# A change to a kernel

A Trainium2 kernel in Tile for eight cores. Each change is traced through the code before it is run; then its result is given, and at the end why.

## The inputs

From the reference program:

~~~python
D_MODEL = 2048
BATCH = 1
SEQ = 256
DEPTH = 1
GRID_W = 64
CTX_LEN = 256
N_HEADS_ATTN = 16
HEAD_DIM = 64
D_ATTN = N_HEADS_ATTN * HEAD_DIM
D_MIX = D_MODEL
D_CONV = D_MIX - D_ATTN
N_CONV_GROUPS = 16
CONV_WIDTH = 3
WIN_H = 8
WIN_W = 16
ROW_BLOCK = 2
D_FF = 5632
ROPE_BASE = 10000.0
EPS = 1e-6
N_MOD = 9
SPLITS = (D_ATTN, 2 * D_ATTN, 3 * D_ATTN, 3 * D_ATTN + D_CONV, 3 * D_ATTN + 2 * D_CONV)
D_IN = 3 * D_ATTN + 3 * D_CONV
kernel_name = "hybrid_na_shortconv_macaron_dit_layer"
_drawn_inputs = setup_float32
def setup_float32(seed: int = 0) -> dict:
    key = jax.random.key(0)
    ks = jax.random.split(key, 24)
    f32 = jnp.float32
    L, D = DEPTH, D_MODEL
    def nrm(k, shape, s):
        return jax.random.normal(k, shape, f32) * s
    def gain(k, shape):
        return 1.0 + 0.05 * jax.random.normal(k, shape, f32)
    return {
        "x": nrm(ks[0], (BATCH, SEQ, D), 1.0),
        "c": nrm(ks[1], (BATCH, D), 1.0),
        "ctx": nrm(ks[2], (BATCH, CTX_LEN, D), 1.0),
        "c_ctx": nrm(ks[3], (D,), 1.0),
        "w_ada": nrm(ks[4], (L, D, N_MOD * D), 0.5 * D ** -0.5),
        "b_ada": nrm(ks[5], (L, N_MOD * D), 0.02),
        "ff1_norm": gain(ks[6], (L, D)),
        "ff1_w_in": nrm(ks[7], (L, D, 2 * D_FF), D ** -0.5),
        "ff1_w_out": nrm(ks[8], (L, D_FF, D), D_FF ** -0.5),
        "mix_norm": gain(ks[9], (L, D)),
        "w_in": nrm(ks[10], (L, D, D_IN), D ** -0.5),
        "q_norm": gain(ks[11], (L, HEAD_DIM)),
        "k_norm": gain(ks[12], (L, HEAD_DIM)),
        "rpb": nrm(ks[13], (L, N_HEADS_ATTN, 2 * WIN_H - 1, 2 * WIN_W - 1), 0.1),
        "conv_w": nrm(ks[14], (L, CONV_WIDTH, D_CONV), CONV_WIDTH ** -0.5),
        "conv_b": nrm(ks[15], (L, D_CONV), 0.02),
        "out_norm_attn": gain(ks[16], (L, D_ATTN)),
        "out_norm_conv": gain(ks[17], (L, D_CONV)),
        "w_out": nrm(ks[18], (L, D_MIX, D), D_MIX ** -0.5),
        "ff2_norm": gain(ks[19], (L, D)),
        "ff2_w_in": nrm(ks[20], (L, D, 2 * D_FF), D ** -0.5),
        "ff2_w_out": nrm(ks[21], (L, D_FF, D), D_FF ** -0.5),
    }
def setup_float32(seed=0):
    import zlib
    import numpy as np
    out = dict(_drawn_inputs(seed))
    spreads = {}
    factors = {'ff1_norm': 7.116,
     'mix_norm': 2.911,
     'q_norm': 8.0,
     'k_norm': 8.0,
     'rpb': 40.716,
     'conv_b': 64.0,
     'out_norm_attn': 25.79,
     'out_norm_conv': 25.75,
     'ff2_norm': 8.0}
    for name, (base, spread) in spreads.items():
        noise = np.random.default_rng([zlib.crc32(name.encode()), seed]).standard_normal(out[name].shape)
        drawn = base * np.exp(spread * noise) if base else spread * noise
        out[name] = __import__('jax').numpy.asarray(drawn.astype(out[name].dtype))
    for name, factor in factors.items():
        out[name] = (out[name] * factor).astype(out[name].dtype)
    return out
def setup_inputs():
    return {k: jnp.asarray(v).astype(jnp.bfloat16) for k, v in setup_float32(0).items()}
~~~

## The kernel

This version passes the check below. Parts that the changes do not touch are left out, as marked.

~~~python
import numpy as np
import ml_dtypes
import concourse.bass as bass
import concourse.tile as tile
from concourse import mybir
BF = mybir.dt.bfloat16
F32 = mybir.dt.float32
F16 = mybir.dt.float16
HS = 2.0 ** -6
ALU = mybir.AluOpType
ACT = mybir.ActivationFunctionType
AX = mybir.AxisListType
GROUPS = [list(range(8))]
D = 2048
# ... lines 15 to 28 left out
def _tables():
# ... lines 30 to 35 left out
    rope = np.stack([np.tile(cs.T, (2, 1)), np.tile(sn.T, (2, 1))], 1).astype(np.float32)
    qc = np.arange(64)
    st = np.clip(qc - 8, 0, 48)
    kc = np.arange(64)
    ok = (kc[None] >= st[:, None]) & (kc[None] < st[:, None] + 16)
# ... lines 41 to 48 left out
    return np.ascontiguousarray(rope.reshape(128, 512)), cst, eye
def kernel(tc, ins, outs):
# ... lines 51 to 58 left out
    with (
        tc.sbuf_pool(name="cst", bufs=1) as cp,
        tc.sbuf_pool(name="wts", bufs=1) as wp,
        tc.sbuf_pool(name="act", bufs=1) as ap,
        tc.psum_pool(name="ps", bufs=1) as pp,
        tc.manual_schedule(engines={ET.PE, ET.SP, ET.Pool, ET.DVE, ET.Activation}),
    ):
        def T(shape, dt=F32, name=None, tag=None, pool=ap, **kw):
# ... lines 67 to 75 stand in the diff
        def bulk(out, in_, depth=None, after=None):
            depth = depth or DEPTH[0]
            i = nc.sync.dma_start(out=out, in_=in_)
            if len(hist) >= depth:
                tc.add_manual_dep(i.ins, hist[-depth].ins.name, SYNC, reason="throttle")
            if after is not None:
                tc.add_manual_dep(i.ins, after.ins.name, SYNC, reason="throttle")
            hist.append(i)
            return i
        cs_raw = T([128, 2, 16], BF, "cs_raw")
        nc.scalar.dma_start(out=cs_raw[:, 0, :], in_=ins["c"][0].rearrange("(p k) -> p k", k=16))
        nc.scalar.dma_start(out=cs_raw[:, 1, :], in_=ins["c_ctx"].rearrange("(p k) -> p k", k=16))
        xt = [T([128, 2048], BF, f"xt{i}", tag=f"tok{i}") for i in range(2)]
        for i in range(2):
            nc.scalar.dma_start(out=xt[i][:], in_=ins["x"][0, i * 128:(i + 1) * 128, :])
        cbf = T([128, 768], BF, "cbf", pool=cp)
# ... lines 92 to 96 left out
        par = T([32, 128], BF, "par", pool=cp)
        rows = [("ff1_norm", 0, 2), ("mix_norm", 2, 2), ("ff2_norm", 4, 2), ("out_norm_attn", 6, 1), ("out_norm_conv", 7, 1), ("conv_b", 11, 1)]
# ... lines 99 to 102 left out
        def load_ada(j, after=None):
            t = wp.tile([128, 16, 256], BF, name=f"ada{j}", tag=ADA_SLOT[j])
# ... lines 105 to 112 left out
        for nm, r0, n in rows:
            nc.gpsimd.dma_start(out=par[r0:r0 + n, :], in_=ins[nm][0].rearrange("(r q) -> r q", q=128))
        nc.gpsimd.dma_start(out=par[8:11, :], in_=ins["conv_w"][0])
        eyf = T([128, 128], F32, "eyf", pool=cp)
        nc.gpsimd.dma_start(out=eyf[:], in_=eyef[:, :])
        w1v = ins["ff1_w_in"][0].rearrange("(k p) (s c) -> p k s c", p=128, s=2)
        w2v = ins["ff2_w_in"][0].rearrange("(k p) (s c) -> p k s c", p=128, s=2)
        def load_ffin(v, nm, ks, ts, after=None):
            for k in ks:
                t = wp.tile([128, 2, 704], BF, name=f"{nm}{k}", tag=f"ffin{k}")
                bulk(t[:], v[:, k, :, bass.ds(pid * 704, 704)], after=after)
                after = None
                ts.append(t)
        w1 = []
        load_ffin(w1v, "w1_", range(4), w1)
        w1o = [wp.tile([128, 2, 2048], BF, name=f"w1o{i}", tag=f"wq{i}") for i in (2,)]
        nc.vector.memset(w1o[0][64:128, 1, :], 0.0)
        ones = T([128, 128], BF, "ones", pool=cp)
# ... lines 131 to 133 left out
        ident16 = T([128, 128], F16, "ident16", pool=cp)
        nc.vector.tensor_copy(ident16[:], ident)
        perm16 = T([128, 128], F16, "perm16", pool=cp)
        nc.vector.tensor_copy(perm16[:], cbf[:, 512:640])
        csv = T([128, 16, 2], F16, "csv", pool=cp)
# ... lines 139 to 141 left out
        def rsqrt(dst, src, scale, bias, shape, nm):
            m = shape[1]
            x = T(shape, F32, f"rqx{nm}")
            y = T(shape, F32, f"rqy{nm}")
            t = T(shape, F32, f"rqt{nm}")
            nc.vector.tensor_scalar(x[:], src, 256.0 * scale, 256.0 * bias, ALU.mult, ALU.add)
            nc.vector.tensor_scalar(t[:].bitcast(I32), x[:].bitcast(I32), 1, None, ALU.logical_shift_right)
            nc.vector.tensor_scalar(y[:].bitcast(I32), t[:].bitcast(I32), -1, 0x5F3759DF, ALU.mult, ALU.add)
            for off in (-3.0, -12.0):
                o = dst if off == -12.0 else y[:]
                if m <= 2:
                    for c in range(m):
                        nc.vector.scalar_tensor_tensor(t[:, c:c + 1], y[:, c:c + 1], y[:, c:c + 1], x[:, c:c + 1], ALU.mult, ALU.mult)
                else:
                    nc.vector.tensor_tensor(t[:], y[:], y[:], ALU.mult)
                    nc.vector.tensor_tensor(t[:], t[:], x[:], ALU.mult)
                nc.vector.scalar_tensor_tensor(o, t[:], off, y[:], ALU.add, ALU.mult)
        def norm_a(i, t, nm):
            ss = T([128, 1], F32, f"{nm}ss{i}")
            junk = T([128, 2048], BF, f"junk{nm}{i}", tag="snd0")
            nc.scalar.activation(junk[:], t[:], ACT.Square, accum_out=ss[:])
            rs = T([128, 1], F32, f"{nm}rs{i}")
            rsqrt(rs[:], ss[:], 1.0 / D, EPS, [128, 1], f"{nm}{i}")
            nc.vector.tensor_scalar(t[:].bitcast(F16), t[:], rs[:], None, ALU.mult)
        def norm_b(xT, i, t):
            t16 = t[:].bitcast(F16)
            for g in range(2):
                ps = PS([128, 8, 128], F16)
# ... lines 170 to 172 left out
                (nc.vector.tensor_copy if g else nc.scalar.copy)(xT[:, g * 8:(g + 1) * 8, i * 128:(i + 1) * 128], ps[:])
        xnT = T([128, 16, 256], F16, "xnT")
# ... lines 175 to 180 left out
        pt = T([128, 32], F32, "pt", pool=cp)
# ... lines 182 to 193 left out
        def ada_scale(j, grow, dst, mul=1.0):
            ps = ada_mm(j)
            t = T([128, 2, 2], F32, f"adat{j}")
            nc.vector.tensor_tensor(t[:], ps[:], bias2(j, pb1), ALU.add)
            g = pt[:, grow:grow + 2].unsqueeze(2).to_broadcast([128, 2, 2])
            if mul != 1.0:
                nc.vector.scalar_tensor_tensor(dst, t[:], float(mul), g, ALU.mult, ALU.mult)
            else:
                nc.vector.tensor_tensor(dst, t[:], g, ALU.mult)
# ... lines 203 to 205 left out
        def ada_gate(j, dst, mul):
            ps = ada_mm(j)
            nc.vector.tensor_tensor(dst, ps[:], bias2(j), ALU.add)
            if mul != 1.0:
                nc.vector.tensor_scalar(dst, dst, mul, None, ALU.mult)
        def ag(out, in_, pat, stream=None, extra=()):
            pairs = [(out, in_, pat)] + list(extra)
            with tc.collective(replica_groups=GROUPS, shared_outs=[o for o, _, _ in pairs], sems=1, stream=stream) as cc:
# ... lines 214 to 217 left out
                cc.wait_inc(recv, n, acquire=[o for o, _, _ in pairs])
        def ag2(out, in_, out2, in2, mid=None):
            with tc.collective(replica_groups=GROUPS, shared_outs=[out, out2], sems=2) as cc:
                r0, r1 = cc.sems
                n0 = cc.remote_dma_broadcast_einops(out, in_, remote_sem=r0, repeat="R p f -> S p R f")
                if mid:
                    mid()
                n1 = cc.remote_dma_broadcast_einops(out2, in2, remote_sem=r1, repeat="R p f -> S p R f")
                cc.wait_inc(r0, n0, acquire=[out])
                cc.wait_inc(r1, n1, acquire=[out2])
        def a2a(out, in_, stream=None):
            with tc.collective(replica_groups=GROUPS, shared_outs=[out], sems=1, stream=stream) as cc:
                (recv,) = cc.sems
                n = cc.remote_dma_broadcast_einops(out, in_, remote_sem=recv, rearrange="R p S f -> S p R f")
# ... lines 232 to 243 left out
        rope = T([128, 2, 256], F16, "rope", pool=cp)
        nc.gpsimd.dma_start(out=rope[:].rearrange("p a b -> p (a b)"), in_=ropet[:, :])
        qkg = T([128, 2], BF, "qkg", pool=cp)
        for j, nm in enumerate(("q_norm", "k_norm")):
            for hh in range(2):
                nc.gpsimd.dma_start(out=qkg[hh * 64:(hh + 1) * 64, j:j + 1], in_=ins[nm][0].rearrange("(p o) -> p o", o=1))
        bias = T([128, 2, 2, 256], BF, "bias", pool=cp)
        rp = ins["rpb"]
        for qt in range(2):
# ... lines 253 to 266 left out
        hidx = T([128, 6, 256], F16, "hidx")
        hidc = T([128, 6, 256], F16, "hidc")
        nc.vector.memset(hidx[64:128, 5, :], 0.0)
        nc.vector.memset(hidc[64:128, 5, :], 0.0)
        def silu_to(src, n, nm, p=128):
# ... lines 272 to 278 left out
        nbank[0] = 0
        banks = [PS([128, 512], F32) for _ in range(6)]
# ... lines 281 to 292 left out
        csd = T([128, 2, 256], BF, "csd")
# ... lines 294 to 302 left out
        wo = wp.tile([128, 16, 256], BF, name="wo", tag="wo")
# ... lines 304 to 327 left out
        nbank[0] = 0
# ... lines 329 to 336 left out
        class FFIn:
            def __init__(self, w, h, n, nm):
                self.w, self.h, self.n, self.nm = w, h, n, nm
                ps = PS([128, n], F32)
# ... lines 341 to 344 left out
            def pair(self, i, dst, dst5):
                n = self.n
                ps = PS([128, 2, n], F32)
                for s in range(2):
                    for k in range(16):
                        nc.tensor.matmul(ps[:, s, :], lhsT=lhs_in(self.w, k, 5 * s + i), rhs=self.h(k), start=(k == 0), stop=(k == 15))
                s = silu_to(ps[:, 0, :], n, f"sil{i % 2}")
                swiglu(dst, s, self.prev, ps[0:64, 1, :])
                self.prev = ps[64:128, 1, :]
                if i == 4:
                    swiglu(dst5, self.s5, self.prev, None)
# ... lines 356 to 359 left out
        for i in range(5):
            ffc.pair(i, hidc[:, i, :], hidc[:, 5, :])
            if i == 0:
                ada_gate(2, gate1[:], 0.5 / HS)
            elif i == 1:
                ada_scale(4, 2, g2[:], HS)
# ... lines 366 to 369 left out
        class FF2In:
            def __init__(self, w, h, n, nm):
                self.w, self.h, self.n, self.nm = w, h, n, nm
                ps = PS([128, n + 1], F32)
# ... lines 374 to 376 left out
            def begin(self, rb):
                n, self.rb, ps = self.n, rb, self.ps0
                bi = T([128, 1], F32, f"ffb5{self.nm}")
                nc.scalar.copy(bi[:], ps[:, n:n + 1])
                t = T([128, n], F32, f"fft5{self.nm}", tag="cgs")
                nc.vector.tensor_tensor(t[:], ps[:, 0:n], rb, ALU.mult)
                self.prev = (t[64:128], bi[64:128])
                self.s5 = T([128, n], F32, f"s5{self.nm}", tag=f"s5{self.nm[-1]}")
                nc.scalar.activation(self.s5[0:64], t[0:64], ACT.Silu, bias=bi[0:64], scale=1.0)
            def pair(self, i):
                n = self.n
                ps = PS([128, 2, n + 1], F32)
                for s in range(2):
                    for k in range(16):
                        nc.tensor.matmul(ps[:, s, :], lhsT=lhs_in(self.w, k, 5 * s + i), rhs=self.h[:, k, 0:n + 1], start=(k == 0), stop=(k == 15))
                return ps
            def finish(self, i, ps, dst, dst5):
                n = self.n
                bi = T([128, 2], F32, f"ffb{i % 3}")
                nc.scalar.copy(bi[:], ps[:, :, n])
                t = T([128, 2, n], F32, f"fft{i % 3}", tag=("ta0", "tb0", "tc0")[i % 3])
                nc.vector.tensor_tensor(t[:], ps[:, :, 0:n], self.rb.unsqueeze(1).to_broadcast([128, 2, n]), ALU.mult)
                s = T([128, n], F32, f"sil{i % 3}h", tag=f"sil{i % 2}")
                nc.scalar.activation(s[:], t[:, 0, :], ACT.Silu, bias=bi[:, 0:1], scale=1.0)
                nc.vector.scalar_tensor_tensor(dst[0:64], self.prev[0], self.prev[1], s[0:64], ALU.add, ALU.mult)
                nc.vector.scalar_tensor_tensor(dst[64:128], t[0:64, 1, :], bi[0:64, 1:2], s[64:128], ALU.add, ALU.mult)
                self.prev = (t[64:128, 1, :], bi[64:128, 1:2])
                if i == 4:
                    nc.vector.scalar_tensor_tensor(dst5[0:64], self.prev[0], self.prev[1], self.s5[0:64], ALU.add, ALU.mult)
        def shard_T(src, nm):
            o = T([128, 2, 256], F32, nm)
            ps = PS([128, 2, 256], BF)
# ... lines 409 to 415 left out
        nc.vector.tensor_scalar(qg[:, 1:2], qkg[:, 1:2], 8.0, None, ALU.mult)
        zp = T([128, 258], F32, "zp", tag="zp")
        nc.vector.memset(zp[:], 0.0)
        eps = {}
        for nm, v in (("d", HS * HS * EPS), ("h", 64 * EPS), ("o", EPS)):
            eps[nm] = T([128, 1], F32, f"eps{nm}")
            nc.vector.memset(eps[nm][:], v)
        def ars(dst, src, scale, nm):
            nc.scalar.activation(dst, src, ACT.Abs_reciprocal_sqrt, bias=eps[nm][:], scale=scale)
        warm = T([128, 1], F32, "warm")
        ars(warm[:], ones[:, 0:1], 1.0, "o")
        xTs = shard_T(xs, "xTs")
        cTs = shard_T(csd, "cTs")
        def ff1_out_part(hid, half, snd, Ss):
            for S in Ss:
                d = S * 2 + half
                ps = PS([128, 256], F32)
                for k in range(6):
                    nc.tensor.matmul(ps[:], lhsT=w1o[k // 2][:, k % 2, d * 128:(d + 1) * 128], rhs=hid[:, k, :], start=(k == 0), stop=(k == 5))
                (nc.vector.tensor_copy if S % 2 else nc.scalar.copy)(snd[:, S, :], ps[:])
        def resid(dst, rcv, base, gate):
            nc.vector.tensor_tensor(rcv[:, 0:4, :], rcv[:, 0:4, :], rcv[:, 4:8, :], ALU.add)
# ... lines 438 to 450 stand in the diff
            rsqrt(r[:], r[:], HS * HS / D, HS * HS * EPS, [128, m], f"c{nm}")
            return r
        def bcast_cols(dst, r, m, nm):
            ps = PS([128, m, 128], F32)
            for j in range(m):
                dg = T([128, 128], F32, f"dg{j}")
                nc.vector.tensor_scalar(dg[:], eyf[:], r[:, j:j + 1], None, ALU.mult)
                nc.tensor.matmul(ps[:, j, :], lhsT=onesf[:], rhs=dg[:], start=True, stop=True)
            nc.scalar.copy(dst, ps[:])
        FT = {"x": "xnT", "c": "cnT", "f0": "tok0", "f1": "tok1"}
        class Share:
            def __init__(self, n, nm):
                self.n, self.nm, self.m = n, nm, n // 128
                self.xb = T([128, 2, n + 2], F16, f"xb{nm}")
                self.sq = T([128, 2, n], BF, f"sq{nm}", tag="hsqq" if nm == "f1" else "sq")
                self.full = T([128, 8, 2, n + 2], F16, f"full{nm}", tag=FT[nm])
                self.h = self.full[:].rearrange("p r h f -> p (r h) f")
                self.bufs()
            def shift(self, sh):
                nc.vector.tensor_copy(self.xb[:, :, self.n:self.n + 2], sh.unsqueeze(2).to_broadcast([128, 2, 2]))
            def half(self, h, x1, gm):
                nc.vector.tensor_scalar(self.xb[:, h, 0:self.n], x1, gm, None, ALU.mult)
                nc.scalar.activation(self.sq[:, h, :], x1, ACT.Square)
# ... lines 474 to 481 stand in the diff
                return self.full[:, :, h, :], self.xb[:, h, :]
            def rstd(self):
                return rstd_cols(self.r8[:], self.m, self.nm)
        for qt in range(2):
            nc.vector.tensor_tensor(bias[:, qt], bias[:, qt], mask.unsqueeze(1).to_broadcast([128, 2, 256]), ALU.add)
        GA = "R p f -> S p R f"
        A2 = "R p S f -> S p R f"
        x1 = xTs
        x1c = cTs
        shx = Share(256, "x")
        shx.shift(s2[:, :, 0])
        shc = Share(256, "c")
        shc.shift(s2[:, :, 1])
        rx = [T([128, 8, 256], F16, f"rcvx{h}", tag=f"rcv{h}") for h in range(2)]
        rc = [T([128, 8, 256], F16, f"rcvc{h}", tag=f"tok{h}") for h in range(2)]
        cx = tc.collective(replica_groups=GROUPS, sems=9,
                           shared_outs=[t[:] for t in rx + rc] + [shx.full[:], shx.r8[:], shc.full[:], shc.r8[:]])
# ... lines 499 to 525 stand in the diff
        def x_res():
            resid(x1[:, 1, :], rx[1], xTs[:, 1, :], gate1[:, 1, 0:1])
            shx.half(1, x1[:, 1, :], g2[:, 1, 0:1])
# ... lines 529 to 549 stand in the diff
            r = T([128, m], F32, f"cs{nm}")
            last[0] = nc.vector.tensor_reduce(r[:], r8.rearrange("p r m -> p m r"), AX.X, ALU.add)
            return r
        last = [None]
        rcx = core_sum(shx.r8[:], 2, "x")
        ars(rcx[:], rcx[:], HS * HS / D, "d")
        qT = T([128, 256], F16, "qT")
# ... lines 557 to 565 stand in the diff
        def scaled(ps, rb, nm, tag):
            b = T([128, 1], F32, f"b{nm}")
            nc.scalar.copy(b[:], ps[:, 256:257])
            t = T([128, 256], F32, f"t{nm}", tag=tag)
            nc.vector.tensor_tensor(t[:], ps[:, 0:256], rb, ALU.mult)
            return t, b
        def head_a(ps, rb, j, nm, tag, dt):
            t, b = scaled(ps, rb, nm, tag)
            sq = T([128, 256], BF, f"hsq{nm}")
            nc.scalar.activation(sq[:], t[:], ACT.Square, bias=b[:], scale=1.0)
            g = T([128, 256], dt, f"hg{nm}")
            nc.vector.tensor_scalar(g[:], t[:], b[:], qg[:, j:j + 1], ALU.add, ALU.mult)
            return g, sq
        def head_ss(sq):
            ps = PS([128, 256], F32)
            nc.tensor.matmul(ps[:], lhsT=blk, rhs=sq[:], start=True, stop=True)
            return ps
        def head_sqrt(ps, nm, tag):
            r = T([128, 256], F32, f"hr{nm}", tag=tag)
            ars(r[:], ps[:], 1.0, "h")
            return r
        def head_rot_mm(g):
# ... lines 588 to 606 stand in the diff
            return fin
        qp = proj(0, hmx)
        bcast_cols(rbx[:].rearrange("p (a b) -> p a b", a=2), rcx, 2, "rx")
        resid(x1c[:, 0, :], rc[0], cTs[:, 0, :], gate1[:, 0, 1:2])
        shc.half(0, x1c[:, 0, :], g2[:, 0, 1:2])
        o, i = shc.ap(0)
# ... lines 613 to 650 stand in the diff
        load_ada(8)
# ... lines 652 to 672 stand in the diff
            qt, h = u
            hp = slice(h * 64, (h + 1) * 64)
            ks = slice(lo * 256, (lo + 1) * 256)
            nc.tensor.matmul(scb[u][:, ks], lhsT=qT[hp, qt * 128:(qt + 1) * 128], rhs=kT[hp, ks], start=False, stop=True, skip_group_check=True)
        mx = T([128, 2, 4], F32, "mx")
# ... lines 678 to 696 stand in the diff
        def soft_a(u):
            qt, h = u
            i = qt * 2 + h
            nc.vector.tensor_reduce(mx[:, 1, i:i + 1], scb[u][:, 256:512], AX.X, ALU.max, negate=True)
            nc.vector.tensor_tensor(nm[:, i:i + 1], mx[:, 0, i:i + 1], mx[:, 1, i:i + 1], ALU.min)
            nc.scalar.activation(prt[qt][:, h, :], scb[u][:], ACT.Exp, bias=nm[:, i:i + 1], accum_out=sums[:, i:i + 1])
        def soft_b(u):
            qt, h = u
            i = qt * 2 + h
# ... lines 706 to 721 stand in the diff
            asn = T([128, 128], BF, f"asn{qt}")
            asq = T([128, 128], BF, f"asq{qt}")
            nc.scalar.activation(asn[0:64], po[0][0:64], ACT.Identity, scale=pt[0:64, 6:7])
            nc.vector.tensor_scalar(asn[64:128], po[1][64:128], pt[64:128, 6:7], None, ALU.mult)
            for h in range(2):
                hp = slice(h * 64, (h + 1) * 64)
                nc.scalar.activation(asq[hp], po[h][hp], ACT.Square)
            return asn, asq
        cvf = T([128, 8, 256], BF, "cvf", tag="snd0")
        c8 = T([128, 8, 2], F32, "c8")
        ccol = T([128, 2], F32, "ccol")
        cvs = T([128, 256], BF, "cvs")
        af = [T([128, 8, 128], BF, f"af{qt}", tag=f"rcv{qt}") for qt in range(2)]
        a8 = [T([128, 8, 1], F32, f"a8{qt}") for qt in range(2)]
        acol = [T([128, 1], F32, f"acol{qt}") for qt in range(2)]
        ff = [T([128, 8, 2, 130], F16, f"fullf{t}", tag=f"tok{t}") for t in range(2)]
        f8 = [T([128, 8, 1], F32, f"r8f{t}") for t in range(2)]
        xb = [T([128, 2, 130], F16, f"xbf{t}") for t in range(2)]
        fcol = [T([128, 1], F32, f"colf{t}") for t in range(2)]
        cx = tc.collective(replica_groups=GROUPS, shared_outs=[cvf[:], c8[:]] + [t[:] for t in af + a8 + ff + f8], sems=5)
        cc = cx.__enter__()
        sm = cc.sems
        def gather(pairs, sem):
            return sum(cc.remote_dma_broadcast_einops(o, i, remote_sem=sem, repeat=GA) for o, i in pairs)
# ... lines 746 to 787 stand in the diff
        cc.wait_inc(sm[2], ncv, acquire=[cvf[:], c8[:]])
        cc.wait_inc(sm[1], na[1], acquire=[af[1][:], a8[1][:]])
        def w_out_mm(s, src, tok):
            ps = PS([128, 256], F32)
# ... lines 792 to 811 stand in the diff
            nc.vector.tensor_scalar(xb[t][:, 0, 0:128], px[:, 0, :], g3[:, 0, 0:1], None, ALU.mult)
            nc.scalar.activation(xb[t][:, 1, 0:128], px[:, 1, :], ACT.Identity, scale=g3[:, 1, 0:1])
            n = gather([(ff[t][:].rearrange("p r h f -> p r (h f)"), xb[t][:].rearrange("p h f -> p (h f)"))], sm[3 + t])
            junk = T([128, 256], BF, f"jf{t}", tag="csq")
            nc.scalar.activation(junk[:], x2tok[:, t, :], ACT.Square, accum_out=fcol[t][:])
            nf.append(n + gather([(f8[t][:], fcol[t][:])], sm[3 + t]))
        ada_gate(8, gate3[:], 0.5)
        for t in range(2):
            cc.wait_inc(sm[3 + t], nf[t], acquire=[ff[t][:], f8[t][:]])
        cx.__exit__(None, None, None)
        nc.scalar.activation(warm[:], g3[:, 0, 0:1], ACT.Silu)
        for k in range(5):
            bulk(w2o[k // 2][:, k % 2], w2ov[k * 128:(k + 1) * 128, :, bass.ds(pid * 256, 256)])
# ... lines 825 to 830 stand in the diff
            ls = T([64, 128], BF, f"ls{t}")
# ... lines 832 to 850 stand in the diff
            lo2.append(lf)
        for t in range(2):
            ps = PS([128, 256], F32)
            seq = [(hid2[t][0][:, r, a, :], w2o[a // 2][:, a % 2, r, :]) for a in range(3) for r in range(8)]
            seq += [(hid2[t][1][:, r, a, :], w2o[(3 + a) // 2][:, (3 + a) % 2, r, :]) for a in range(2) for r in range(8)]
            seq += [(lo2[t][:, a, :], w2l[:, a, :]) for a in range(4)]
            for i, (l, r) in enumerate(seq):
                nc.tensor.matmul(ps[:], lhsT=l, rhs=r, start=(i == 0), stop=(i == len(seq) - 1))
            ot = T([128, 256], F32, f"ot{t}", tag=f"ta{t}")
            nc.vector.tensor_tensor(ot[:], ps[:], gtok[:], ALU.mult)
            ob = T([128, 256], BF, f"ob{t}")
            nc.vector.tensor_tensor(ob[:], ot[:], x2tok[:, t, :], ALU.add)
            of = T([128, 8, 256], BF, f"of{t}", tag=f"rcv{t}")
            ag(of[:], ob[:], "R p f -> S p R f")
            nc.sync.dma_start(out=outs[0][0, t * 128:(t + 1) * 128, :], in_=of[:].rearrange("p r f -> p (r f)"))
~~~

## The check

Each version is built for the chip and then run in the instruction-level simulator with its race detector on. The run must end, and the outputs must be finite and agree with the reference within bounds. A version can fail by a data race, a semaphore race, a deadlock, NaN or inf, wrong values, a read of memory that it has not written, or a refusal by the build. The simulator fills memory that was never written with NaN and refuses most reads of bytes that still belong to an earlier tile. Tile gives a tile its slot at its first write; tiles of one tag take their slots in the order in which the code first writes them, while other ready work may be reordered; a deadlock over slots is found when the kernel is built.

## Change 1, to the kernel above

~~~diff
--- before.py
+++ after.py
@@ -67,9 +67,9 @@
             return pool.tile(shape, dt, name=name, tag=tag or name, **kw)
         nbank = [0]
         rot = list(range(8))
-        def PS(shape, dt=F32):
-            b = rot[nbank[0] % len(rot)]
-            nbank[0] += 1
+        def PS(shape, dt=F32, bank=None):
+            b = rot[nbank[0] % len(rot)] if bank is None else bank
+            nbank[0] += bank is None
             return pp.tile(shape, dt, name=f"bank{b}", tag=f"bank{b}")
         hist = []
         DEPTH = [4]
@@ -438,13 +438,13 @@
             nc.vector.tensor_tensor(rcv[:, 0:2, :], rcv[:, 0:2, :], rcv[:, 2:4, :], ALU.add)
             nc.vector.tensor_tensor(rcv[:, 0, :], rcv[:, 0, :], rcv[:, 1, :], ALU.add)
             nc.vector.scalar_tensor_tensor(dst, rcv[:, 0, :], gate, base, ALU.mult, ALU.add)
-        def stats_col(dst, srcs, n):
+        def stats_col(dst, srcs, n, bank=None, copy=None):
             m = n // 128
-            ps = PS([128, m], F32)
+            ps = PS([128, m], F32, bank)
             for t in range(m):
                 for i, q in enumerate(srcs):
                     nc.tensor.matmul(ps[:, t:t + 1], lhsT=q[:, t * 128:(t + 1) * 128], rhs=ones[:, 0:1], start=(i == 0), stop=(i == len(srcs) - 1))
-            nc.vector.tensor_copy(dst, ps[:])
+            (copy or nc.vector.tensor_copy)(dst, ps[:])
         def rstd_cols(r8, m, nm):
             r = T([128, m], F32, f"rc{nm}")
             nc.vector.tensor_reduce(r[:], r8.rearrange("p r m -> p m r"), AX.X, ALU.add)
@@ -474,8 +474,8 @@
             def bufs(self):
                 self.r8 = T([128, 8, self.m], F32, f"r8{self.nm}")
                 self.col = T([128, self.m], F32, f"col{self.nm}")
-            def stats(self):
-                stats_col(self.col[:], [self.sq[:, 0, :], self.sq[:, 1, :]], self.n)
+            def stats(self, copy=None):
+                stats_col(self.col[:], [self.sq[:, 0, :], self.sq[:, 1, :]], self.n, copy=copy)
             def ap(self, h=None):
                 if h is None:
                     return self.full[:].rearrange("p r h f -> p r (h f)"), self.xb[:].rearrange("p h f -> p (h f)")
@@ -499,27 +499,32 @@
         cc = cx.__enter__()
         sm = cc.sems
         LO, HI = range(4), range(4, 8)
-        def send(hid, half, rcv, sem, mid=None):
+        def send(hid, half, rcv, sem, mid={}):
             snd = T([128, 8, 256], F16, f"snd{half}")
-            ff1_out_part(hid, half, snd, LO)
-            if mid:
-                mid()
-            ff1_out_part(hid, half, snd, HI)
+            for S in range(8):
+                ff1_out_part(hid, half, snd, range(S, S + 1))
+                if S in mid:
+                    mid[S]()
             return cc.remote_dma_broadcast_einops(rcv[half][:], snd[:], remote_sem=sem, rearrange=A2)
-        def rows(gate, name, dt, tag=None):
-            gbc = T([128, 2, 128], F32, "gbc", tag="sil0")
+        def rows(gate, name, dt, tag=None, gtag="sil0"):
+            gbc = T([128, 2, 128], F32, "gbc", tag=gtag)
             for h in range(2):
                 nc.vector.tensor_copy(gbc[:, h, :], gate[:, h, 0:1].to_broadcast([128, 128]))
-            gps = PS([128, 256], F32)
-            for h in range(2):
-                nc.tensor.matmul(gps[:, h * 128:(h + 1) * 128], lhsT=gbc[:, h, :], rhs=eyf[:], start=True, stop=True)
-            o = T([128, 256], dt, name, tag=tag)
-            nc.scalar.copy(o[:], gps[:])
-            return o
+            def fin():
+                gps = PS([128, 256], F32)
+                for h in range(2):
+                    nc.tensor.matmul(gps[:, h * 128:(h + 1) * 128], lhsT=gbc[:, h, :], rhs=eyf[:], start=True, stop=True)
+                o = T([128, 256], dt, name, tag=tag)
+                nc.scalar.copy(o[:], gps[:])
+                return o
+            return fin
         gate2 = T([128, 2, 2], F32, "gate2")
         n = send(hidx, 0, rx, sm[0])
         cc.wait_inc(sm[0], n, acquire=[rx[0][:]])
-        n = send(hidx, 1, rx, sm[1])
+        grow = []
+        def gate_wo(q):
+            nc.vector.tensor_tensor(wo[:, q * 4:q * 4 + 4, :], wo[:, q * 4:q * 4 + 4, :], grow[0][:].unsqueeze(1).to_broadcast([128, 4, 256]), ALU.mult)
+        n = send(hidx, 1, rx, sm[1], {3: lambda: ada_gate(5, gate2[:], 1.0), 5: lambda: grow.append(rows(gate2, "grow", F16)), 7: lambda: grow.insert(0, grow[0]())})
         resid(x1[:, 0, :], rx[0], xTs[:, 0, :], gate1[:, 0, 0:1])
         shx.half(0, x1[:, 0, :], g2[:, 0, 0:1])
         cc.wait_inc(sm[1], n, acquire=[rx[1][:]])
@@ -529,21 +534,16 @@
             o, i = shx.ap()
             return cc.remote_dma_broadcast_einops(o, i, remote_sem=sm[2], repeat=GA)
         nx = []
-        nc0 = send(hidc, 0, rc, sm[4], lambda: nx.append(x_res()))
+        nc0 = send(hidc, 0, rc, sm[4], {0: lambda: gate_wo(0), 1: lambda: gate_wo(1), 3: lambda: nx.append(x_res()),
+                                        5: lambda: gate_wo(2), 6: lambda: gate_wo(3)})
         hmx = shx.h
         snd = T([128, 8, 256], F16, "snd1")
         ff1_out_part(hidc, 1, snd, range(1))
-        ada_gate(5, gate2[:], 1.0)
-        ff1_out_part(hidc, 1, snd, range(1, 2))
-        grow = rows(gate2, "grow", F16)
-        ff1_out_part(hidc, 1, snd, range(2, 3))
-        for q in range(4):
-            nc.vector.tensor_tensor(wo[:, q * 4:q * 4 + 4, :], wo[:, q * 4:q * 4 + 4, :], grow[:].unsqueeze(1).to_broadcast([128, 4, 256]), ALU.mult)
         shx.stats()
         nx.append(cc.remote_dma_broadcast_einops(shx.r8[:], shx.col[:], remote_sem=sm[3], repeat=GA))
         cc.wait_inc(sm[2], nx[0], acquire=[shx.full[:]])
         cc.wait_inc(sm[3], nx[1], acquire=[shx.r8[:]])
-        ff1_out_part(hidc, 1, snd, range(3, 8))
+        ff1_out_part(hidc, 1, snd, range(1, 8))
         nc1 = cc.remote_dma_broadcast_einops(rc[1][:], snd[:], remote_sem=sm[5], rearrange=A2)
         cc.wait_inc(sm[4], nc0, acquire=[rc[0][:]])
         def core_sum(r8, m, nm):
@@ -557,9 +557,9 @@
         kT = T([128, 512], F16, "kT")
         vv = T([128, 4, 128], BF, "vv")
         rbx = T([128, 256], F32, "rbx")
-        def proj(s, h, ks=range(16), ps=None):
+        def proj(s, h, ks=range(16), ps=None, bank=None):
             ks = list(ks)
-            ps = PS([128, 257], F32) if ps is None else ps
+            ps = PS([128, 257], F32, bank) if ps is None else ps
             for k in ks:
                 nc.tensor.matmul(ps[:], lhsT=wmix[s // 2][:, k, s % 2, :], rhs=h[:, k, 0:257], start=(k == 0), stop=(k == 15))
             return ps
@@ -588,19 +588,20 @@
             ps = PS([128, 256], F32)
             nc.tensor.matmul(ps[:], lhsT=perm16[:], rhs=g[:], start=True, stop=True)
             return ps
-        def head_rot(g, pr, r, dst, ta, tb):
+        def rot_a(g, ta):
             t1 = T([128, 256], F16, "rot1", tag=ta)
+            nc.vector.tensor_tensor(t1[:], g[:], rope[:, 0, :], ALU.mult)
+            return t1
+        def rot_b(pr, tb):
             t2 = T([128, 256], F16, "rot2", tag=tb)
-            nc.vector.tensor_tensor(t1[:], g[:], rope[:, 0, :], ALU.mult)
             nc.vector.tensor_tensor(t2[:], pr[:], rope[:, 1, :], ALU.mult)
-            nc.vector.tensor_tensor(t1[:], t1[:], t2[:], ALU.add)
-            nc.vector.tensor_tensor(dst, t1[:], r[:], ALU.mult)
-        def v_T(ps, rb, nm, tag, t0):
+            return t2
+        def v_T(ps, rb, nm, tag, t0, bank=None):
             t, b = scaled(ps, rb, nm, tag)
             vb = T([128, 256], BF, f"vb{nm}")
             nc.scalar.activation(vb[:], t[:], ACT.Identity, bias=b[:], scale=1.0)
             def fin():
-                pv = PS([128, 2, 128], BF)
+                pv = PS([128, 2, 128], BF, bank)
                 for tt in range(2):
                     nc.tensor.transpose(pv[:, tt, :], vb[:, tt * 128:(tt + 1) * 128], ident)
                 nc.scalar.copy(vv[:, t0:t0 + 2, :], pv[:])
@@ -613,38 +614,30 @@
         nh0 = cc.remote_dma_broadcast_einops(o, i, remote_sem=sm[6], repeat=GA)
         cc.wait_inc(sm[5], nc1, acquire=[rc[1][:]])
         kp = proj(1, hmx)
-        gq, sqq = head_a(qp, rbx[:], 0, "q", "ta0", F16)
         resid(x1c[:, 1, :], rc[1], cTs[:, 1, :], gate1[:, 1, 1:2])
         shc.half(1, x1c[:, 1, :], g2[:, 1, 1:2])
         o, i = shc.ap(1)
         nh1 = cc.remote_dma_broadcast_einops(o, i, remote_sem=sm[7], repeat=GA)
-        prq = head_rot_mm(gq)
-        rq = head_sqrt(head_ss(sqq), "q", "tc0")
         vp = proj(2, hmx)
-        gk, sqk = head_a(kp, rbx[:], 1, "k", "ta1", F16)
-        shc.stats()
+        shc.stats(nc.scalar.copy)
         n2 = cc.remote_dma_broadcast_einops(shc.r8[:], shc.col[:], remote_sem=sm[8], repeat=GA)
         cc.wait_inc(sm[6], nh0, acquire=[shc.full[:]])
         cc.wait_inc(sm[7], nh1, acquire=[shc.full[:]])
         cc.wait_inc(sm[8], n2, acquire=[shc.r8[:]])
         cx.__exit__(None, None, None)
-        head_rot(gq, prq, rq, qT[:], "tb0", "cgs")
+        gq, sqq = head_a(qp, rbx[:], 0, "q", "ta0", F16)
+        gk, sqk = head_a(kp, rbx[:], 1, "k", "ta1", F16)
+        conv1 = proj(4, hmx)
+        prq = head_rot_mm(gq)
+        ssq = head_ss(sqq)
         prk = head_rot_mm(gk)
-        rk = head_sqrt(head_ss(sqk), "k", "tc1")
-        conv1 = proj(4, hmx)
-        vx_fin = v_T(vp, rbx[:], "vx", "ta0", 0)
-        head_rot(gk, prk, rk, kT[:, 0:256], "tb1", "cgs")
-        x1tok = T([128, 2, 256], F32, "x1tok", tag="cTs")
-        pxt = PS([128, 2, 256], F32)
-        for t in range(2):
-            for h in range(2):
-                nc.tensor.transpose(pxt[:, t, h * 128:(h + 1) * 128], x1[:, h, t * 128:(t + 1) * 128], eyf[:])
-        nc.scalar.copy(x1tok[:], pxt[:])
-        vx_fin()
-        hmc = shc.h
+        ssk = head_ss(sqk)
+        rq = head_sqrt(ssq, "q", "tc0")
+        rk = head_sqrt(ssk, "k", "tc1")
         rcc = core_sum(shc.r8[:], 2, "c")
+        ars(rcc[:], rcc[:], HS * HS / D, "d")
         here = last[0]
-        ars(rcc[:], rcc[:], HS * HS / D, "d")
+        t1q, t1k = rot_a(gq, "tb0"), rot_a(gk, "tb1")
         load_ada(7, here)
         load_ada(6)
         load_ffin(w2v, "w2_", range(6, 16), w2)
@@ -652,21 +645,33 @@
         w2o = [wp.tile([128, 2, 8, 256], BF, name=f"w2o{i}", tag=f"wq{i}") for i in range(3)]
         w2l = wp.tile([128, 4, 256], BF, name="w2l", tag="w2l")
         w2ov = ins["ff2_w_out"][0].rearrange("(r f) c -> f r c", r=8)
+        hmc = shc.h
         kcp = proj(1, hmc, range(0, 16, 2))
-        proj(1, hmc, range(1, 16, 2), kcp)
         rbc = T([128, 256], F32, "rbc")
         bcast_cols(rbc[:].rearrange("p (a b) -> p a b", a=2), rcc, 2, "rc")
-        c1t, c1b = scaled(conv1, rbx[:], "c1", "tb0")
+        proj(1, hmc, range(1, 16, 2), kcp)
+        vx_fin = v_T(vp, rbx[:], "vx", "ta0", 0)
+        c1t, c1b = scaled(conv1, rbx[:], "c1", "sil1")
+        t2q, t2k = rot_b(prq, "cgs"), rot_b(prk, "ta1")
+        for t1, t2 in ((t1q, t2q), (t1k, t2k)):
+            nc.vector.tensor_tensor(t1[:], t1[:], t2[:], ALU.add)
+        nc.vector.tensor_tensor(qT[:], t1q[:], rq[:], ALU.mult)
         nc.scalar.activation(c1t[:], c1t[:], ACT.Identity, bias=c1b[:], scale=1.0)
+        gc, sqc_ = head_a(kcp, rbc[:], 1, "kc", "ta1", F32)
+        nc.vector.tensor_tensor(kT[:, 0:256], t1k[:], rk[:], ALU.mult)
         g3 = T([128, 2, 2], F32, "g3")
         s3 = T([128, 2, 2], F32, "s3")
         gate3 = T([128, 2, 2], F32, "gate3")
         UNITS = [(qt, h) for qt in range(2) for h in range(2)]
+        vcp = proj(2, hmc, range(8))
+        vx_fin()
+        sskc = head_ss(sqc_)
+        proj(2, hmc, range(8, 16), vcp)
+        rkc = head_sqrt(sskc, "kc", "tc1")
+        nc.scalar.activation(warm[:], rkc[:, 0:1], ACT.Exp, scale=0.0)
         b0 = nbank[0]
+        BK = [rot[(b0 + i) % 8] for i in range(8)]
         scb = {u: PS([128, 512], F32) for u in UNITS}
-        order = [rot[(b0 + i) % 8] for i in range(8)]
-        rot[:] = order[4:]
-        nbank[0] = 0
         for u in UNITS:
             nc.tensor.matmul(scb[u][:, 0:256], lhsT=anti, rhs=bias[:, u[0], u[1], :], start=True, stop=False, skip_group_check=True)
         def qk(u, lo):
@@ -678,19 +683,14 @@
         nm = T([128, 4], F32, "nm")
         for u in UNITS:
             qk(u, 0)
-        vcp = proj(2, hmc)
-        gc, sqc_ = head_a(kcp, rbc[:], 1, "kc", "ta1", F32)
-        rkc = head_sqrt(head_ss(sqc_), "kc", "tc1")
-        nc.scalar.activation(warm[:], rkc[:, 0:1], ACT.Exp, scale=0.0)
-        for i, u in enumerate(UNITS[:2]):
-            nc.vector.tensor_reduce(mx[:, 0, i:i + 1], scb[u][:, 0:256], AX.X, ALU.max, negate=True)
         nc.vector.tensor_tensor(kT[:, 256:512], gc[:], rkc[:], ALU.mult)
-        conv2 = proj(5, hmx)
-        for u in UNITS[:2]:
+        def lmax(i):
+            nc.vector.tensor_reduce(mx[:, 0, i:i + 1], scb[UNITS[i]][:, 0:256], AX.X, ALU.max, negate=True)
+        lmax(0)
+        lmax(1)
+        for u in UNITS:
             qk(u, 1)
-        vc_fin = v_T(vcp, rbc[:], "vc", "ta0", 2)
-        for u in UNITS[2:]:
-            qk(u, 1)
+        conv2 = proj(5, hmx, bank=BK[4])
         prt = [T([128, 2, 512], F16, f"pr{qt}", tag=("hidx", "hidc")[qt]) for qt in range(2)]
         sums = T([128, 4], F32, "sums")
         dgs = {}
@@ -706,16 +706,18 @@
             nc.vector.reciprocal(sums[:, i:i + 1], sums[:, i:i + 1])
             dgs[u] = T([128, 128], F16, f"sdg{i}")
             nc.vector.tensor_scalar(dgs[u][:], ident16[:], sums[:, i:i + 1], None, ALU.mult)
-        def soft_c(u):
+        def soft_c(u, bank):
             qt, h = u
-            ps = PS([128, 4, 128], F32)
+            ps = PS([128, 4, 128], F32, bank)
             for kt in range(4):
                 nc.tensor.matmul(ps[:, kt, :], lhsT=prt[qt][:, h, kt * 128:(kt + 1) * 128], rhs=dgs[u][:], start=True, stop=True)
             pT = T([128, 4, 128], F16, f"pT{qt}{h}", tag={(0, 0): "tb1", (1, 0): "rbc"}.get(u))
-            (nc.vector.tensor_copy if h else nc.scalar.copy)(pT[:], ps[:])
-            return pT
-        def pv(qt, pts):
-            po = [PS([128, 128], F32) for _ in range(2)]
+            return pT, ps
+        def soft_d(u, pT):
+            (nc.vector.tensor_copy if u[1] else nc.scalar.copy)(pT[0][:], pT[1][:])
+            return pT[0]
+        def pv(qt, pts, banks):
+            po = [PS([128, 128], F32, b) for b in banks]
             for h in range(2):
                 for kt in range(4):
                     nc.tensor.matmul(po[h][:], lhsT=vv[:, kt, :], rhs=pts[h][:, kt, :], start=(kt == 0), stop=(kt == 3))
@@ -746,42 +748,51 @@
         yc = T([128, 256], F32, "yc")
         soft_a((0, 0))
         soft_a((0, 1))
+        vc_fin = v_T(vcp, rbc[:], "vc", "ta0", 2, BK[5])
+        lmax(2)
         soft_b((0, 0))
         soft_b((0, 1))
-        conv0 = proj(3, hmx)
         vc_fin()
+        p00, p01 = soft_c((0, 0), BK[6]), soft_c((0, 1), BK[7])
+        p00 = soft_d((0, 0), p00)
+        lmax(3)
+        soft_a((1, 0))
+        soft_a((1, 1))
+        p01 = soft_d((0, 1), p01)
+        conv0 = proj(3, hmx, bank=BK[5])
         c2t, c2b = scaled(conv2, rbx[:], "c2", "tc0")
         nc.vector.scalar_tensor_tensor(zp[:, 1:257], c2t[:], c2b[:], c1t[:], ALU.add, ALU.mult)
-        p00, p01 = soft_c((0, 0)), soft_c((0, 1))
-        for i, u in enumerate(UNITS[2:]):
-            nc.vector.tensor_reduce(mx[:, 0, i + 2:i + 3], scb[u][:, 0:256], AX.X, ALU.max, negate=True)
-        soft_a((1, 0))
-        soft_a((1, 1))
-        nc.scalar.activation(yc[:], zp[:, 0:256], ACT.Identity, bias=pt[:, 11:12], scale=pt[:, 8:9])
-        c0t, c0b = scaled(conv0, rbx[:], "c0", "csd")
-        ada_scale(7, 4, g3[:], HS)
-        rot[:] = order[:2] + order[4:]
-        nbank[0] = 0
-        asn, asq = pv(0, (p00, p01))
         soft_b((1, 0))
         soft_b((1, 1))
-        stats_col(acol[0][:], [asq[:]], 128)
+        asn, asq = pv(0, (p00, p01), BK[0:2])
+        nc.scalar.activation(yc[:], zp[:, 0:256], ACT.Identity, bias=pt[:, 11:12], scale=pt[:, 8:9])
+        p10, p11 = soft_c((1, 0), BK[7]), soft_c((1, 1), BK[4])
+        stats_col(acol[0][:], [asq[:]], 128, BK[6])
         na = [gather([(af[0][:], asn[:]), (a8[0][:], acol[0][:])], sm[0])]
+        c0t, c0b = scaled(conv0, rbx[:], "c0", "csd")
+        p11 = soft_d((1, 1), p11)
+        p10 = soft_d((1, 0), p10)
         nc.vector.scalar_tensor_tensor(yc[:], zp[:, 1:257], pt[:, 9:10], yc[:], ALU.mult, ALU.add)
-        p10, p11 = soft_c((1, 0)), soft_c((1, 1))
-        rot[:] = order
-        nbank[0] = 0
         nc.vector.scalar_tensor_tensor(yc[:], zp[:, 2:258], pt[:, 10:11], yc[:], ALU.mult, ALU.add)
         nc.vector.scalar_tensor_tensor(yc[:], c0t[:], c0b[:], yc[:], ALU.add, ALU.mult)
         nc.vector.tensor_scalar(cvs[:], yc[:], pt[:, 7:8], None, ALU.mult)
         csq = T([128, 256], BF, "csq")
         nc.scalar.activation(csq[:], yc[:], ACT.Square)
-        stats_col(ccol[:], [csq[:]], 256)
+        asn, asq = pv(1, (p10, p11), BK[2:4])
+        stats_col(ccol[:], [csq[:]], 256, BK[6])
         ncv = gather([(cvf[:], cvs[:]), (c8[:], ccol[:])], sm[2])
-        asn, asq = pv(1, (p10, p11))
-        stats_col(acol[1][:], [asq[:]], 128)
+        stats_col(acol[1][:], [asq[:]], 128, BK[0])
         na.append(gather([(af[1][:], asn[:]), (a8[1][:], acol[1][:])], sm[1]))
+        rot[:] = [BK[i] for i in (1, 5, 6, 7, 4, 0, 2, 3)]
+        nbank[0] = 0
+        ada_scale(7, 4, g3[:], HS)
         ada_shift(6, s3[:])
+        x1tok = T([128, 2, 256], F32, "x1tok", tag="cTs")
+        pxt = PS([128, 2, 256], F32)
+        for t in range(2):
+            for h in range(2):
+                nc.tensor.transpose(pxt[:, t, h * 128:(h + 1) * 128], x1[:, h, t * 128:(t + 1) * 128], eyf[:])
+        nc.scalar.copy(x1tok[:], pxt[:])
         for t in range(2):
             nc.vector.tensor_copy(xb[t][:, :, 128:130], s3[:, :, 0].unsqueeze(2).to_broadcast([128, 2, 2]))
         cc.wait_inc(sm[0], na[0], acquire=[af[0][:], a8[0][:]])
@@ -792,20 +803,22 @@
             for r in range(8):
                 nc.tensor.matmul(ps[:], lhsT=src[:, r, tok], rhs=wo[:, s * 8 + r, :], start=(r == 0), stop=(r == 7))
             return ps
-        ra = []
-        for r8, m, n_ in ((a8[0], 1, "a0"), (c8, 2, "cv"), (a8[1], 1, "a1")):
-            r = core_sum(r8[:], m, n_)
+        def rcol(r8, m, nm):
+            r = core_sum(r8[:], m, nm)
             ars(r[:], r[:], 1.0 / 1024, "o")
-            ra.append(r)
+            return r
         x2tok = x1tok
         nf = []
-        pa0 = w_out_mm(0, af[0], slice(0, 128))
+        rcv = None
         for t in range(2):
             tok = slice(t * 128, (t + 1) * 128)
-            pa = w_out_mm(0, af[1], slice(0, 128)) if t else pa0
+            pa = w_out_mm(0, af[t], slice(0, 128))
             pc = w_out_mm(1, cvf, tok)
-            nc.vector.scalar_tensor_tensor(x2tok[:, t, :], pa[:], ra[2 * t][:, 0:1], x1tok[:, t, :], ALU.mult, ALU.add)
-            nc.vector.scalar_tensor_tensor(x2tok[:, t, :], pc[:], ra[1][:, t:t + 1], x2tok[:, t, :], ALU.mult, ALU.add)
+            ra = rcol(a8[t], 1, f"a{t}")
+            if t == 0:
+                rcv = rcol(c8, 2, "cv")
+            nc.vector.scalar_tensor_tensor(x2tok[:, t, :], pa[:], ra[:, 0:1], x1tok[:, t, :], ALU.mult, ALU.add)
+            nc.vector.scalar_tensor_tensor(x2tok[:, t, :], pc[:], rcv[:, t:t + 1], x2tok[:, t, :], ALU.mult, ALU.add)
             px = PS([128, 2, 128], F32)
             for h in range(2):
                 nc.tensor.transpose(px[:, h, :], x2tok[:, t, h * 128:(h + 1) * 128], eyf[:])
@@ -825,6 +838,7 @@
         for r in range(8):
             bulk(w2l[r * 16:(r + 1) * 16], ins["ff2_w_out"][0, r * 704 + 640:(r + 1) * 704, :].rearrange("(a p) c -> p a c", p=16)[:, :, bass.ds(pid * 256, 256)])
         hid2, lo2 = [], []
+        grows = rows(gate3, "gtok", F32, "yc", "rbx")
         rb2 = [T([128, 128], F32, f"rb2{t}") for t in range(2)]
         for t in range(2):
             hs = T([128, 5, 128], BF, f"hs{t}", tag=("hidx", "hidc")[t])
@@ -832,19 +846,24 @@
             hf_ = [T([128, 8, 3, 128], BF, f"hfa{t}", tag=("xnT", "cnT")[t]), T([128, 8, 2, 128], BF, f"hfb{t}", tag=f"snd{t}")]
             lf = T([128, 4, 128], BF, f"lf{t}", tag=("sq", "csd")[t])
             ff2 = FF2In(w2, ff[t][:].rearrange("p r h f -> p (r h) f"), 128, f"f{t}")
+            held = []
             for i in range(5):
-                ps = ff2.pair(i)
-                if i == 0:
+                held.append((i, ff2.pair(i)))
+                if i == 0 and t == 0:
+                    continue
+                if i == 1 - t:
                     if t == 0:
                         bcast_cols(rb2[0][:].unsqueeze(1), rstd_cols(f8[0][:], 1, "f0"), 1, "f0")
                     ff2.begin(rb2[t][:])
-                ff2.finish(i, ps, hs[:, i, :], ls)
+                for j, ps in held:
+                    ff2.finish(j, ps, hs[:, j, :], ls)
+                held = []
                 if i == 2:
                     ag(hf_[0][:].rearrange("p r a f -> p r (a f)"), hs[:, 0:3, :].rearrange("p a f -> p (a f)"), "R p f -> S p R f")
-                if i == 2 and t == 0:
+                if i == 3 and t == 0:
                     bcast_cols(rb2[1][:].unsqueeze(1), rstd_cols(f8[1][:], 1, "f1"), 1, "f1")
-                if i == 3 and t == 0:
-                    gtok = rows(gate3, "gtok", F32, "yc")
+                if i == 4 and t == 0:
+                    gtok = grows()
             ag(hf_[1][:].rearrange("p r a f -> p r (a f)"), hs[:, 3:5, :].rearrange("p a f -> p (a f)"), "R p f -> S p R f",
                extra=[(lf[:], ls[:], "R (a p) f -> S (R p) a f")])
             hid2.append(hf_)
~~~

### Trace

1. The hunks, in order.
 - `PS` gains `bank`, which bypasses the rotation counter.
 - `stats_col` gains `bank` and `copy`, `Share.stats` gains `copy`.
 - `send` takes a dict `mid` and runs `ff1_out_part` one S at a time. `rows` is split into DVE copies and a `fin` (one PSUM tile, matmuls, ACT copy), and gains `gtag`.
 - `ada_gate(5)`, `grow` and the `wo` scaling move into `send` callbacks. Shares of `hidc` half 1 regroup to `range(1)` and `range(1, 8)`.
 - `proj` and `v_T` gain `bank`. `head_rot` splits into `rot_a` and `rot_b`.
 - The q/k/conv1 section is reordered: `head_a` moves after `vp` and `cx.__exit__`, `v_T(vp, ...)` moves after the `rbc` broadcast, and `pxt` moves to the end of attention.
 - kc/vc projections move before the `scb` allocation. `BK` replaces `order`, and softmax, conv and pv use explicit banks.
 - `w_out` computes rstd columns in its loop (`rcol`).
 - FF2 holds pair 0 for t=0. `grows` uses tags `yc` and `rbx`.

2. `send` and the callbacks. For `send(hidx, 1, ...)`, S runs 0..7. At S=3 `gate2` is written; at 5 `grow` becomes `[fin]`; at 7 `grow[0]()` runs and its tile is inserted at index 0. `gate_wo` first runs in the next `send` at S=0, so `grow[0]` is the tile. The four q slices 0:4, 4:8, 8:12 and 12:16 each appear once (S=0, 1, 5, 6). `x_res` is appended at S=3, after `rx[1]` was waited on by `cc.wait_inc(sm[1], n, ...)`. The shares `range(1)` plus `range(1, 8)` still cover 8. No byte is lost here.

3. Rotating banks from `qp` on. `order = [rot[(b0 + i) % 8] ...]` in the passing code, and `BK` now, both index eight entries, so `rot` has eight here. Count the `PS` calls relative to `qp`:
 - 0 `qp`, 1 `bcast_cols` for `rbx`, 2 `kp`, 3 `vp`, 4 `shc.stats`, 5 `conv1`, 6 `prq`, 7 `ssq`.
 - 8 `prk` on slot 0, 9 `ssk` on slot 1, 10 `kcp` on slot 2, 11 `bcast_cols` for `rbc` on slot 3.
 - 12 `vcp` on 4, 13 `vx_fin` on 5, 14 `sskc` on 6, then `scb` on 7, 0, 1, 2.
 `resid`, `half`, `core_sum`, `ars`, `rot_a`, `load_ada` and `load_ffin` call no `PS` in the printed lines.

4. For each reuse, are all readers of the old tile emitted before the new one's first write? Slot 0: `qp` is read by `head_a(qp, ...)`, emitted before `prk`. Slot 1: the `rbx` copy stands inside its `bcast_cols`. Slot 2: `kp` is read by `head_a(kp, ...)` before `kcp`. These are in order.

5. Slot 3. The old tile is `vp`. Its readers are in `v_T`, through `scaled`: `nc.scalar.copy(b[:], ps[:, 256:257])` on ACT and `nc.vector.tensor_tensor(t[:], ps[:, 0:256], rb, ALU.mult)` on DVE. In the new text the order is `kcp = proj(1, hmc, range(0, 16, 2))`, `bcast_cols(rbc...)`, `proj(1, hmc, range(1, 16, 2), kcp)`, `vx_fin = v_T(vp, rbx[:], "vx", "ta0", 0)`. So the broadcast tile takes the bank before either reader of `vp` is emitted.

6. Does any earlier line read `vp` and finish it? Between `vp = proj(2, hmx)` and `v_T(vp, ...)` no line names `vp`. The pool is `pp = tc.psum_pool(name="ps", bufs=1)`, one slot per bank tag, so there is no second buffer.

7. The waits on that slot. PE: the `rbc` matmul `nc.tensor.matmul(ps[:, j, :], lhsT=onesf[:], ...)` waits for `vp` to be released, hence for the ACT bias copy and the DVE multiply. ACT: `nc.scalar.copy(dst, ps[:])` of the broadcast stands ahead of the `vp` bias copy, and waits for that matmul. The Trainium skill's PSUM page states that the ScalarE queue is strict FIFO, so the bias copy cannot start first once queued in this order. The cycle is ACT copy of `rbc`, PE matmul, release of `vp`, ACT copy of `vp`.

8. Could the `vp` readers be scheduled ahead as ready work? All five engines are listed in `tc.manual_schedule(engines={ET.PE, ET.SP, ET.Pool, ET.DVE, ET.Activation})`, and the removed `rot[:] = order[4:]` juggling kept live banks out of the rotation, consistent with emitted order being kept. If reordering did happen, the cycle would open. In the old text `vp` was call 5 and its reader came before the next call on that slot (call 13), so the passing version never tested this.

9. The later banks. `BK` = slots 7, 0, 1, 2, 3, 4, 5, 6. `kcp` is read by `head_a(kcp, ...)` before `scb` takes slot 2. `conv1` (slot 5) is read by `scaled(conv1, ...)` before `vx_fin()`. `prq` is read by `rot_b` before `sskc`. `vcp` (BK[5]) is read by `v_T` before `vc_fin()`. `p10` on BK[7] follows `soft_d((0, 1))`; `p11` on BK[4] follows `scaled(conv2, ...)`; pv uses BK[0:2] and BK[2:4] after `soft_a`; `acol` and `ccol` reuse BK[6] after copies. Slot 3 alone is out of order.

10. Tags. `t2k` on `ta1` follows both reads of k's `t`, and kc's `t` follows the add that reads `t2k`. `pT` for (0,0) on `tb1` follows the multiply into `kT[:, 0:256]`, and (1,0) on `rbc` follows `v_T(vcp, ...)`. `gbc` on `rbx` is 2·128·4 = 1024 bytes, as is `rbx`, whose last reader `c0` is earlier. `c1t` on `sil1` follows the FF1 silus.

11. FF2, t=0: i=0 is held; i=1 computes `rb2[0]`, calls `begin`, then finishes 0 and 1 in order. t=1: begin at i=0, with `rb2[1]` written at t=0, i=3. `gtok` is made at t=0, i=4, before its reader. Nothing fails there.

12. Weighing. The one fault is the bank of `vp`, reused by the `rbc` broadcast before the reads of `vp`, with ACT holding its copies in the wrong order. In emitted order this is a certain cycle, to be met when the kernel is built. The forecast is a deadlock; the doubt is whether ready work may move past the blocked copy.

Verdict before the run: it deadlocks (chance of passing: 8 in 100).

### Result

The version deadlocked.

~~~text
concourse.bass_interp.DeadlockException: Deadlock detected!
Tile bank7_1622 (needed by I-1625, InstMatmult from kernel.py::458) is waiting for a slot of tag 'bank7' (without tag= or offset=, a tile's tag is its name) of pool 'ps' (bufs=1); all of that tag's slots are held by bank7_1500.
Tile w2o0_1608 (needed by I-2088, InstDMACopy from kernel.py::78) is waiting for a slot of tag 'wq0' of pool 'wts' (bufs=1); all of that tag's slots are held by ada7_1579.
If the tiles on a line above must be live at the same time, raise bufs= for their tag or give some of them another tag.
Core 0, ins I-1628, InstMatmult from kernel.py::458 deadlocked waiting for instruction I-1625, InstMatmult from kernel.py::458 to start in instruction I-1628
Core 0, ins I-1629, InstTensorCopy from kernel.py::459 deadlocked waiting for instruction I-1625, InstMatmult from kernel.py::458 to complete in instruction I-1629
Core 0, ins I-1629, InstTensorCopy from kernel.py::459 deadlocked waiting for instruction I-1628, InstMatmult from kernel.py::458 to complete in instruction I-1629
Core 0, ins I-1630, InstMatmult from kernel.py::564 deadlocked waiting for instruction I-1628, InstMatmult from kernel.py::458 to start in instruction I-1630
Core 0, ins I-1631, InstMatmult from kernel.py::564 deadlocked waiting for instruction I-1630, InstMatmult from kernel.py::564 to start in instruction I-1631
Core 0, ins I-1632, InstMatmult from kernel.py::564 deadlocked waiting for instruction I-1631, InstMatmult from kernel.py::564 to start in instruction I-1632
Core 0, ins I-1636, InstMatmult from kernel.py::564 deadlocked waiting for instruction I-1635, InstMatmult from /opt
~~~

## Why change 1 failed

Another version passed the same check. Against the failing version:

~~~diff
--- before.py
+++ after.py
@@ -646,11 +646,11 @@
         w2l = wp.tile([128, 4, 256], BF, name="w2l", tag="w2l")
         w2ov = ins["ff2_w_out"][0].rearrange("(r f) c -> f r c", r=8)
         hmc = shc.h
+        vx_fin = v_T(vp, rbx[:], "vx", "ta0", 0)
         kcp = proj(1, hmc, range(0, 16, 2))
         rbc = T([128, 256], F32, "rbc")
         bcast_cols(rbc[:].rearrange("p (a b) -> p a b", a=2), rcc, 2, "rc")
         proj(1, hmc, range(1, 16, 2), kcp)
-        vx_fin = v_T(vp, rbx[:], "vx", "ta0", 0)
         c1t, c1b = scaled(conv1, rbx[:], "c1", "sil1")
         t2q, t2k = rot_b(prq, "cgs"), rot_b(prk, "ta1")
         for t1, t2 in ((t1q, t2q), (t1k, t2k)):
~~~

The `ps` pool has `bufs=1`, so each bank tag has one slot. The message says `bank7_1622`, needed by the matmul at `kernel.py::458` (inside `bcast_cols`), waits for a slot held by `bank7_1500`.

Counting `PS` calls from `qp` as 0, `vp = proj(2, hmx)` is call 3 and `bcast_cols(rbc[:]..., rcc, 2, "rc")` is call 11. They are eight apart in an eight-entry rotation, so they share a bank. The holder is therefore `vp`.

The only readers of `vp` are in `v_T(vp, ...)`, through `scaled`: `nc.scalar.copy(b[:], ps[:, 256:257])` and the DVE multiply. The change writes that call after the broadcast and after the second `kcp` half. The slot's release thus waits for the bias copy, which comes after the broadcast's own `nc.scalar.copy(dst, ps[:])` on the ACT queue, while that copy waits for the matmul lacking the slot. The listing shows I-1628, I-1629 and the `proj` matmuls (`kernel.py::564`) stuck behind I-1625.

The `wq0` line (`w2o0_1608` behind `ada7_1579`) is likely a consequence: `ada_scale(7, ...)` comes later.

The repair moves `v_T(vp, ...)` ahead of `kcp`, so both reads precede the reuse. It cures the cycle. In the earlier passing kernel, `vx_fin = v_T(vp, ...)` stood before the call that reused the slot.

On a chip. The build stops while the instructions are being ordered, so no program exists and nothing reaches a chip.

The trace in hindsight. The forecast was right. Steps 3 and 5 to 7 decided it: calls 3 and 11 share a slot, and both readers of `vp` are written after call 11.

Step 8's count for the old text is right. In the old order `qp`, `rbx`, `kp`, `prq`, `ssq`, `vp`, `shc.stats`, `prk` are calls 0 to 7, `ssk` 8, `conv1` 9, `pxt` 10, `vx_fin` 11, `kcp` 12; `vp` is call 5 and call 13 is the `rbc` broadcast, and `v_T(vp, ...)` stands between `conv1` and `pxt`. Two side remarks are inexact, and the forecast rests on neither. Step 1 says that the kc and vc projections move before `scb`, but `kcp` already stood before it and only `vcp` moved. Step 9 puts `acol` on `BK[6]`, which holds for `acol[0]` only: `acol[1]` uses `BK[0]`.

The result settles step 8's doubt: the reads of `vp` were not moved ahead of the blocked copy. Step 8's reading of `manual_schedule` was a guess.

To carry over. When a change moves the reader of a PSUM tile from a rotating one-slot bank pool, count the allocations from that tile and check that all its readers are written before the call that wraps onto its bank.
